# A change to a kernel

A Trainium2 kernel in raw Bass. Each change is traced through the code before it is run; then its result is given, and at the end why.

## The inputs

From the reference program:

~~~python
D_MODEL = 1024
BATCH = 1
SEQ = 512
DEPTH = 2
DEC_BATCH = 8
DEC_SEQ = 8
PAST_LEN = 512
PAGE_SIZE = 128
N_A_LAYERS = DEPTH // 2
N_B_LAYERS = DEPTH - N_A_LAYERS
HGRN_EXPAND = 128
HGRN_HEADS = D_MODEL // HGRN_EXPAND
HGRN_DK = HGRN_EXPAND
HGRN_DV = D_MODEL // HGRN_HEADS
HGRN_FD = HGRN_HEADS * HGRN_DK
HGRN_CHUNK = 64
FOX_HEAD_DIM = 64
FOX_HEADS = D_MODEL // FOX_HEAD_DIM
FOX_SCALE = FOX_HEAD_DIM ** -0.5
Q_BLOCK = 128
D_FF = ((8 * D_MODEL // 3 + 127) // 128) * 128
CONV_W = 3
EPS = 1e-6
kernel_name = "yoco_hgrn2_fox_convffn_step"
~~~

The reference program's inputs, by name, type and shape:

~~~text
x_prompt: float32 [1, 512, 1024]
x_sample: float32 [8, 8, 1024]
cache_k: float32 [40, 128, 16, 64]
cache_v: float32 [40, 128, 16, 64]
cache_logf: float32 [40, 128, 16]
state_hgrn: float32 [1, 8, 8, 128, 128]
state_conv: float32 [2, 8, 2, 2816]
page_table: int32 [8, 4]
norm_mix: float32 [2, 1024]
norm_ffn: float32 [2, 1024]
hgrn_w_in: float32 [1, 1024, 4096]
hgrn_lb_param: float32 [1, 1024]
hgrn_onorm: float32 [1, 128]
hgrn_w_o: float32 [1, 1024, 1024]
kv_norm: float32 [1024]
w_kvf: float32 [1024, 2064]
fox_b_f: float32 [16]
k_norm: float32 [64]
fox_w_qg: float32 [1, 1024, 2048]
q_norm: float32 [1, 64]
fox_w_o: float32 [1, 1024, 1024]
ffn_w_in: float32 [2, 1024, 5632]
ffn_conv_w: float32 [2, 3, 2816]
ffn_conv_b: float32 [2, 2816]
ffn_w_out: float32 [2, 2816, 1024]
~~~

## The kernel

This version passes the check below. Parts that the changes do not touch are left out, as marked.

~~~python
from contextlib import ExitStack
import concourse.bass as bass
from concourse import mybir
F32 = mybir.dt.float32
F32R = mybir.dt.float32r
U8 = mybir.dt.uint8
I32 = mybir.dt.int32
ALU = mybir.AluOpType
ACT = mybir.ActivationFunctionType
AX = mybir.AxisListType
P = 128
SEQ = 512
NSEQ = 8
DSEQ = 8
NS = NSEQ * DSEQ
T = SEQ + NS
HALF = T // 2
DT = 8
FT = 22
HEADS = 8
FOX = 16
CH = 128
NCH = SEQ // CH
PAGES = 4
# ... lines 25 to 34 left out
G_MIX, G_FFN, G_KV, G_ON, G_K, G_Q, G_BF, G_CW, G_CB = 0, 16, 32, 40, 41, 42, 43, 44, 44 + 2 * 3 * FT
# ... lines 36 to 46 left out
def wait(eng, sem, value):
    if isinstance(value, int) and value <= 0:
        return
    eng.wait_ge(sem, value)
def build(nc, d):
    ctx = ExitStack()
    with ctx:
        def sb(name, shape, dt=F32):
            return ctx.enter_context(nc.sbuf_tensor(name, shape, dt))
        def sem(name):
            return ctx.enter_context(nc.semaphore(name))
# ... lines 58 to 64 left out
        ident = sb("ident", [P, P])
# ... lines 66 to 73 left out
        class Region:
            def __init__(self, tag, offset=base):
                self.tag, self.at = tag, offset
            def __call__(self, name, shape, dt=F32, size=4):
# ... lines 78 to 80 left out
                t = nc.alloc_sbuf_tensor_at(f"{self.tag}_{name}", shape, dt, offset=self.at)
                self.at += (n + 63) // 64 * 64
                assert self.at <= end, (self.tag, name, self.at, end)
                return t
        mx = Region("mix")
        oh = mx("oh", [P, DT, T], F32R)
        ol = mx("ol", [P, DT, T], F32R)
        keep = mx("keep", [P, T])
        mean_head = mx("mean_head", [P, P])
        masks = mx("masks", [P, 6, 32], U8, 1); masks32 = mx("masks32", [P, 6 * 32])
        blk = mx("blk", [P, 8])
        fr = mx("fr", [P, T]); fl = mx("fl", [P, T])
        qr = mx("qr", [P, T]); ql = mx("ql", [P, T])
        gr = mx("gr", [P, T]); gl = mx("gl", [P, T]); gate = mx("gate", [P, T])
        kd0 = fr
        fd = mx("fd", [P, 2, T]); k_ = mx("k", [P, 2, T]); q_ = mx("q", [P, 2, T])
        vT = mx("vT", [P, T])
        qd = mx("qd", [P, 2, T]); dk = mx("dk", [P, 564])
        Ad = mx("Ad", [P, NCH + 1, 32])
        A = mx("A", [P, NCH, P]); As = mx("As", [NS, NS])
        V = mx("V", [P, NCH, P]); Vs = mx("Vs", [NS, P]); Vb = mx("Vb", [P, NSEQ, P])
        kT = mx("kT", [P, NCH, P]); kTs = mx("kTs", [P, P])
        S = mx("S", [P, NCH, P])
        S0 = mx("S0", [P, NSEQ, P]); S1 = mx("S1", [P, NSEQ, P])
        orr = mx("orr", [P, T]); og = mx("og", [P, T])
# ... lines 106 to 117 left out
        k_at = kv.at
        KT = kv("KT", [P, DT, T])
        Vt = kv("Vt", [P, NCH, 8 * P])
        Vst = kv("Vst", [P, 8 * P])
        q_at = kv.at
        QT = kv("QT", [P, DT, T])
# ... lines 124 to 136 left out
        assert t1.at <= q_at + DT * T * 4
        t2 = Region("kvu", q_at + DT * T * 4)
        vT2 = t2("vT2", [P, 2, T])
        t3 = Region("dec", x_at)
        Kd = t3("Kd", [P, PAGES, 8 * P])
# ... lines 142 to 148 stand in the diff
        t4 = Region("att")
        Pr = t4("Pr", [P, 2, 2, SEQ])
        PT = t4("PT", [P, 2, 2, NCH, P])
        Vd = t4("Vd", [P, PAGES, 8 * P]); Pd = t4("Pd", [P, T])
        assert t4.at <= base + 2 * DT * T * 4, t4.at - base
        ah = Region("ao", k_at)("ah", [P, DT, T], F32R)
        al = Region("ao", q_at)("al", [P, DT, T], F32R)
        acc = ctx.enter_context(nc.psum_tensor("acc", [P, 2, 2, 512], F32))
        aux = ctx.enter_context(nc.psum_tensor("aux", [P, 4, 512], F32))
# ... lines 158 to 164 stand in the diff
        def unit_free(i, s):
            g = units.index((i, s)) - 2
# ... lines 167 to 173 stand in the diff
        ld_h = [sem(f"ld_h{i}") for i in range(DT)]
        x_hi, x_lo, sq_done, ssq_done = sem("x_hi"), sem("x_lo"), sem("sq_done"), sem("ssq_done")
        norm_ps, ln_done, rms_done = sem("norm_ps"), sem("ln_done"), sem("rms_done")
        setup = sem("setup")
# ... lines 178 to 192 left out
        gq_ok, kr_ok, ksq_ok, km_ps, kln_ok, krk_ok, kn_ok, v2_ok, v2_ps, vt_ok = [sem(n) for n in (
            "gq_ok", "kr_ok", "ksq_ok", "km_ps", "kln_ok", "krk_ok", "kn_ok", "v2_ok", "v2_ps", "vt_ok")]
# ... lines 195 to 197 left out
        msk_ok, sc_ps, mx_ok, ex_ok, rc_ok, pn_ok, t_ps, pt_ok, pv_ps, go_ok = [sem(n) for n in (
            "msk_ok", "sc_ps", "mx_ok", "ex_ok", "rc_ok", "pn_ok", "t_ps", "pt_ok", "pv_ps", "go_ok")]
        cl_ok, cs_dram, b_in, b_ok, kd_in, vd_in, kn_in, qb_ok, d_ps, dmx_ok, dex_ok, dt_ps, dpt_ok, dpv_ps, oc_ok, og_done, og_ps, dgo_ok = [
            sem(n) for n in ("cl_ok", "cs_dram", "b_in", "b_ok", "kd_in", "vd_in", "kn_in", "qb_ok", "d_ps", "dmx_ok", "dex_ok", "dt_ps",
                             "dpt_ok", "dpv_ps", "oc_ok", "og_done", "og_ps", "dgo_ok")]
# ... lines 203 to 218 left out
        def _(sp):
            sp.dma_start(h[:, 0, :], d["x"][0]).then_inc(ld_h[0], 16)
            sp.dma_start(gains[:], d["gains"]).then_inc(ld_gain, 16)
            def load(pos, src, width=1024):
                wait(sp, lo_done, pos.b - RAW + 1)
                sp.dma_start(w_raw[:, pos.slot, 0:width], src).then_inc(w_in[pos.slot], 16)
# ... lines 225 to 232 left out
            sp.dma_start(ident[:], d["consts"][:, C_ID:C_ID + P]).then_inc(ld_const, 16)
# ... lines 234 to 246 left out
            def ffn(layer, b_in, b_out):
                plain(b_in, 2 * FT, d[f"w_fi{layer}"])
                with sp.Fori(0, 2) as i:
                    for m in range(4):
                        for c, kts in enumerate(FO_K):
# ... lines 252 to 260 left out
            for dst, src in ((pair_mean[:], d["consts"][:, C_PAIR:C_PAIR + P]),
# ... lines 262 to 264 left out
                sp.dma_start(dst, src).then_inc(ld_kv, 16)
# ... lines 266 to 277 left out
            def key_pages(n):
                at = [page(n, j) for j in range(PAGES)]
                wait(sp, d_ps, n)
                for j in range(PAGES):
                    sp.dma_start(Kd[:, j, :], row_of(d["cache_k"], at[j])).then_inc(kd_in, 16)
            def value_pages(n):
                at = [page(n, j) for j in range(PAGES)]
                wait(sp, dpv_ps, n)
                for j in range(PAGES):
                    sp.dma_start(Vd[:, j, :], row_of(d["cache_v"], at[j])).then_inc(vd_in, 16)
            def key_bias(n, k):
                wait(sp, mx_ok, 8 * (n - 1))
                sp.dma_start(NC[:, k], d["c_row"][bass.ds(2 * n, 2)].unsqueeze(0).to_broadcast([P, 2, SEQ])).then_inc(cx_in[k], 16)
            def sample_bias(n):
                wait(sp, dmx_ok, n)
                sp.dma_start(B[:], d["c_samp"][bass.ds(FOX * n, FOX)].unsqueeze(1).to_broadcast([FOX, DSEQ, T])).then_inc(b_in, 16)
# ... lines 294 to 299 left out
            sp.dma_start(tri[:], d["att_masks"][:, 0:P]).then_inc(ld_mask, 16)
# ... lines 301 to 327 left out
        def _(act):
# ... lines 329 to 340 left out
            def gain_hi(dst, m, g):
                nc.scalar.activation(tile_of(dst, m), tile_of(h, m), ACT.Copy, scale=col_of(gains, g + m)).then_inc(x_hi, 1)
            def stats(n):
                act.wait_ge(norm_ps, n + 1)
                nc.scalar.activation(halves(sq[:]), aux[:, 0:2, 0:HALF], ACT.Ln, bias=eps[:, 0:1]).then_inc(ln_done, 1)
                act.wait_ge(ln_done, n + 1)
                nc.scalar.activation(rms[:], sq[:], ACT.Exp, scale=-0.5).then_inc(rms_done, 1)
            def softlog(src, dst, ready, done, n, *used):
# ... lines 349 to 351 left out
                nc.scalar.activation(dst[:], src[:], ACT.Abs).then_inc(done, 1)
                act.wait_ge(done, 3 * n + 1)
                nc.scalar.activation(dst[:], dst[:], ACT.Exp, scale=-1.0).then_inc(done, 1)
                act.wait_ge(done, 3 * n + 2)
                nc.scalar.activation(dst[:], dst[:], ACT.Ln, bias=1.0).then_inc(done, 1)
            def forget(t, par):
                act.wait_ge(lf_ok, t + 1)
                wait(act, z_ok, 8 * (t - 1))
                nc.scalar.activation(fd[:, par, :], fl[:], ACT.Exp).then_inc(fd_ok, 1)
            def keys(t, par):
                act.wait_ge(kd0_ok, t + 1)
                wait(act, kT_ps, t - 1)
                nc.scalar.activation(k_[:, par, :], kd0[:], ACT.Exp).then_inc(k_ok, 1)
            def mixer(t, par, front, rec, tail):
# ... lines 366 to 374 left out
                if rec:
                    act.wait_ge(gl_ok, hd + 1)
                    nc.scalar.activation(gl[:], gl[:], ACT.Exp).then_inc(g_sig, 1)
                if tail:
                    act.wait_ge(on_ps, td + 1)
                    nc.scalar.activation(orr[:, 0:SEQ], aux[:, 3, :], ACT.Ln, bias=eps[:, 0:1]).then_inc(oln_ok, 1)
                    nc.scalar.activation(orr[:, SEQ:T], aux[:, 2, 64:64 + NS], ACT.Ln, bias=eps[:, 0:1]).then_inc(oln_ok, 1)
                    act.wait_ge(oln_ok, 2 * td + 2)
                    nc.scalar.activation(orr[:], orr[:], ACT.Exp, scale=-0.5).then_inc(orr_ok, 1)
# ... lines 384 to 386 left out
                if tail:
                    act.wait_ge(ogg_ok, td + 1)
                    nc.scalar.activation(tile_of(oh, td), og[:], ACT.Copy).then_inc(oh_ok, 1)
# ... lines 390 to 394 left out
                if rec:
                    act.wait_ge(vT_ps, hd + 1)
                    nc.scalar.activation(V[:], aux[:, 3, :].rearrange("p (c s) -> p c s", c=NCH), ACT.Copy).then_inc(v_ok, 1)
                    nc.scalar.activation(Vs[:], aux[0:NS, 2, 0:P], ACT.Copy).then_inc(v_ok, 1)
                    act.wait_ge(kT_ps, hd + 1)
                    nc.scalar.activation(kT[:], aux[:, 3, :].rearrange("p (c s) -> p c s", c=NCH), ACT.Copy).then_inc(kT_ok, 1)
                    nc.scalar.activation(kTs[0:NS, :], aux[0:NS, 2, 0:P], ACT.Copy).then_inc(kT_ok, 1)
                if front:
                    act.wait_ge(ql_ok, t + 1)
                    nc.scalar.activation(ql[:], ql[:], ACT.Exp).then_inc(q_sig, 1)
# ... lines 405 to 423 left out
            def stage0():
# ... lines 425 to 432 left out
                nc.scalar.activation(ql[:], ql[:], ACT.Exp).then_inc(q_sig, 1)
# ... lines 434 to 440 left out
            def ffn(layer, b_in, b_out, g_next, n_norm, h_base, s_base):
# ... lines 442 to 449 left out
                def pair(k, i):
# ... lines 451 to 454 left out
                    for dst, src in ((a_[:, 0:SEQ], u[:, 2:2 + SEQ]),
                                     (a_[:, SEQ:T].rearrange("p (n t) -> p n t", n=NSEQ),
                                      u[:, 2 + SEQ:UW].rearrange("p (n t) -> p n t", n=NSEQ)[:, :, 2:])):
                        nc.scalar.activation(dst, src, ACT.Identity, scale=col_of(gains, cw + 2 * FT + f),
                                             bias=col_of(gains, G_CB + FT * layer + f)).then_inc(c0_ok, 1)
# ... lines 460 to 464 left out
                    nc.scalar.activation(tile_of(gh, f), sil[:], ACT.Copy).then_inc(gh_ok, 1)
# ... lines 466 to 489 left out
            def key_norm(src, p, n, split=None):
                act.wait_ge(kr_ok, n + 1)
                nc.scalar.activation(sq[:], tile_of(src, p), ACT.Square).then_inc(ksq_ok, 1)
# ... lines 493 to 495 left out
                nc.scalar.activation(halves(sq[:]), aux[:, 0:2, 0:HALF], ACT.Ln, bias=eps[:, 0:1]).then_inc(kln_ok, 1)
                wait(act, kn_ok, n)
                act.wait_ge(kln_ok, n + 1)
                nc.scalar.activation(sq[:], sq[:], ACT.Exp, scale=-0.5).then_inc(krk_ok, 1)
            def value_out(p, n):
                act.wait_ge(v2_ps, n + 1)
                nc.scalar.activation(Vt[:, :, bass.ds(P * p, P)], aux[:, 3, :].rearrange("p (c s) -> p c s", c=NCH), ACT.Copy)\
                    .then_inc(vt_ok, 1)
                nc.scalar.activation(Vst[0:NS, bass.ds(P * p, P)], aux[0:NS, 2, 0:P], ACT.Copy).then_inc(vt_ok, 1)
# ... lines 505 to 509 left out
            nc.scalar.activation(fe[:], fe[:], ACT.Exp, scale=-1.0).then_inc(fe_t, 1)
            act.wait_ge(fe_t, 2)
            nc.scalar.activation(fe[:], fe[:], ACT.Ln, bias=1.0).then_inc(fe_t, 1)
            def kv_pair(k, p, i, step, first):
# ... lines 514 to 518 left out
                key_norm(KT, p, p)
# ... lines 520 to 524 left out
            def gate_log_of(p):
# ... lines 526 to 529 left out
                nc.scalar.activation(gate_log[:], gate_log[:], ACT.Exp, scale=-1.0).then_inc(gx_t, 1)
                act.wait_ge(gx_t, 3 * p + 2)
                nc.scalar.activation(gate_log[:], gate_log[:], ACT.Ln, bias=1.0).then_inc(gx_t, 1)
            def gate_exp(p):
                act.wait_ge(rms_done, 3)
                act.wait_ge(gx_ls, p + 1)
                nc.scalar.activation(tile_of(GT, p), tile_of(GT, p), ACT.Exp).then_inc(gt_ok, 1)
            def qg_pair(k, p, i, step, last=False):
# ... lines 538 to 541 left out
                key_norm(QT, p, p + 8, None if last else Pos(B_QG + 3 + 2 * k, i, step))
# ... lines 543 to 548 left out
                qg_pair(0, 2 * i, i, 4)
                qg_pair(1, 2 * i + 1, i, 4)
            qg_pair(0, 6, 3, 4)
            qg_pair(1, 7, 3, 4, True)
# ... lines 553 to 569 stand in the diff
                    nc.scalar.activation(halves(Pd[:]), acc[:, unit_bank(n, 4), :, 0:HALF], ACT.Exp, scale=-1.0, bias=dm[:, 0:1],
                                         accum_out=dm[:, 1:2]).then_inc(dex_ok, 1)
                def sample_copy(n):
                    act.wait_ge(dt_ps, n + 1)
                    wait(act, dpv_ps, n)
                    nc.scalar.activation(PTd[:, 0:PAGES, :], aux[:, 0, :].rearrange("p (c s) -> p c s", c=PAGES), ACT.Copy)\
                        .then_inc(dpt_ok, 1)
                    nc.scalar.activation(PTd[0:NS, PAGES, :], aux[0:NS, 1, 0:P], ACT.Copy).then_inc(dpt_ok, 1)
                def gated_hi(p):
                    act.wait_ge(go_ok, p + 1)
# ... lines 580 to 600 stand in the diff
                        act.wait_ge(k_out[0], 64)
                        act.wait_ge(k_out[1], 64)
                    gated_hi(i - 1)
# ... lines 604 to 617 stand in the diff
                    act.wait_ge(dgo_ok, NSEQ)
                    nc.scalar.activation(ah[:, :, SEQ:T], GT[:, :, SEQ:T], ACT.Copy).then_inc(ah_ok, 1)
            for i in range(NSEQ + 1):
                att(i)
            ffn(1, B_FI1, B_FO1, None, 3, 16, 24)
        @block.vector
        def _(dve):
# ... lines 625 to 633 left out
            def scaled(dst, b, tp, done):
                dve.wait_ge(block_done, b + 1)
                nc.vector.tensor_tensor(halves(dst), acc[:, tp, :, 0:HALF], halves(rms[:]), ALU.mult).then_inc(done, 1)
# ... lines 637 to 640 left out
            def grow(hd, rp, j):
# ... lines 642 to 649 left out
                nc.vector.tensor_tensor(kv[:, :, 0, :], kv[:, :, 0, :], dm_[:, :, 1:2].to_broadcast([P, n, m]), ALU.mult)
                nc.vector.tensor_tensor(qv[:, :, 1, :], qv[:, :, 1, :], dm_[:, :, 0:1].to_broadcast([P, n, m]), ALU.mult)\
# ... lines 652 to 658 left out
            def take(hd, g):
# ... lines 660 to 662 left out
                if g < 6:
                    n = NCH + (g < 4)
                    at = 160 if g == 1 else 0
                    nc.vector.copy_predicated(Ad[:, 0:n, :], masks[:, g:g + 1, :].to_broadcast([P, n, 32]),
                                              aux[:, 1, at:at + 32 * n].rearrange("p (c s) -> p c s", c=n)).then_inc(gram_used, 1)
                elif g == 6:
                    for x in (0, 2):
                        r = slice(32 * x, 32 * x + 32)
                        tc = nc.vector.tensor_copy(A[r, :, 32 * x + 32:32 * x + 64],
                                                   aux[r, 1, 0:P].rearrange("p (c s) -> p c s", c=NCH))
                    tc.then_inc(gram_used, 1)
                else:
                    nc.vector.tensor_copy(A[0:64, :, 64:128], aux[0:64, 1, 0:256].rearrange("p (c s) -> p c s", c=NCH))\
                        .then_inc(gram_used, 1)
            def diagonal_blocks(hd):
                dve.wait_ge(gram_used, 8 * hd + 6)
                wait(dve, o_ps, hd)
                for x in range(4):
                    r = slice(32 * x, 32 * x + 32)
                    nc.vector.tensor_copy(A[r, :, r], Ad[r, 0:NCH, :])
                for x in range(2):
                    r = slice(32 * x, 32 * x + 32)
                    tc = nc.vector.tensor_copy(As[r, r], Ad[r, NCH, :])
                tc.then_inc(a_ok, 1)
            def mixer(t, par, front, rec, tail):
                hd, rp, td = t - 1, 1 - par, t - 2
                b0 = 4 * t
                def new_state(c):
# ... lines 691 to 693 left out
                    nc.vector.tensor_tensor(s1, s1, aux[:, 2, :].rearrange("p (n v) -> p n v", n=4), ALU.add)\
# ... lines 695 to 768 left out
                if rec:
# ... lines 770 to 774 left out
                    for c in range(1, NCH):
                        dve.wait_ge(s_step, 4 * hd + c)
                        nc.vector.scalar_tensor_tensor(out=S[:, c], in0=S[:, c - 1],
                                                       scalar=decay(rp, CH)[:, c:c + 1],
                                                       in1=dv[:, c], op0=ALU.mult, op1=ALU.add).then_inc(s_step, 1)
# ... lines 780 to 812 left out
            def ffn(layer, b_in, b_out, g_next, n_norm, h_base, x_base, t_in, t_out):
# ... lines 814 to 823 left out
                def pair(k, i):
# ... lines 825 to 842 left out
                    at = a_[:, SEQ:T].rearrange("p (n t) -> p n t", n=NSEQ)
                    for j in (1, 0):
# ... lines 845 to 847 left out
                        nc.vector.scalar_tensor_tensor(out=at, in0=us[:, :, j:j + DSEQ], scalar=w, in1=at,
                                                       op0=ALU.mult, op1=ALU.add).then_inc(c2_ok, 1)
# ... lines 850 to 854 left out
                    nc.vector.tensor_tensor(halves(sil[:]), acc[:, 1 - tp, :, 0:HALF], halves(sil[:]), ALU.mult).then_inc(prod_ok, 1)
# ... lines 856 to 881 left out
            def key_gain(dst, p, n, g):
                dve.wait_ge(krk_ok, n + 1)
                nc.vector.scalar_tensor_tensor(out=tile_of(dst, p), in0=tile_of(dst, p), scalar=g, in1=sq[:],
                                               op0=ALU.mult, op1=ALU.mult).then_inc(kn_ok, 1)
# ... lines 886 to 891 left out
            nc.vector.tensor_tensor(halves(fx[:]), acc[0:FOX, T_KV % 2, :, 0:HALF], halves(rms[0:FOX, :]), ALU.mult).then_inc(fx_ok, 1)
            dve.wait_ge(fx_ok, 1)
            nc.vector.sem_inc(evac, 1)
            nc.vector.tensor_scalar(fx[:], fx[:], gains[0:FOX, G_BF:G_BF + 1], None, ALU.add).then_inc(fb_ok, 1)
# ... lines 896 to 900 left out
            nc.vector.tensor_tensor_scan(c16[:], keep_c[0:FOX, :], fx[:], 0.0, ALU.mult, ALU.add).then_inc(c16_ok, 1)
            dve.wait_ge(c16_ok, 1)
            nc.vector.tensor_scalar(c16n[:], c16[:, 0:SEQ], -1.0, None, ALU.mult).then_inc(cl_ok, 1)
            def kv_pair(k, p, i, step, first):
# ... lines 905 to 907 left out
                key_raw(KT, p, p, b, (T_KV + 1) % 2)
# ... lines 909 to 915 left out
                key_gain(KT, p, p, gains[:, G_K:G_K + 1])
# ... lines 917 to 924 left out
            nc.vector.tensor_tensor_scan(C[:, 0:SEQ], keep_c[:, 0:SEQ], CL[:], 0.0, ALU.mult, ALU.add).then_inc(c_scan, 1)
            dve.wait_ge(c_scan, 1)
            nc.vector.tensor_scalar(C[:, SEQ:T], C[:, SEQ:T], C[:, SEQ - 1:SEQ], None, ALU.add).then_inc(c_ok, 1)
# ... lines 928 to 930 left out
            def qg_pair(k, p, i, step, last=False):
# ... lines 932 to 939 left out
                key_raw(QT, p, p + 8, b, T_QG % 2)
# ... lines 941 to 946 left out
                key_gain(QT, p, p + 8, gq[:, 0:1])
                if not last:
                    gate_logsig(p)
            def gate_logsig(p):
                dve.wait_ge(gx_t, 3 * p + 3)
                g = tile_of(GT, p)
                nc.vector.scalar_tensor_tensor(out=g, in0=g, scalar=0.0, in1=gate_log[:], op0=ALU.min, op1=ALU.subtract)\
                    .then_inc(gx_ls, 1)
# ... lines 955 to 957 left out
                qg_pair(0, 2 * i, i, 4)
                qg_pair(1, 2 * i + 1, i, 4)
            qg_pair(0, 6, 3, 4)
            qg_pair(1, 7, 3, 4, True)
# ... lines 962 to 980 stand in the diff
                    dve.wait_ge(b_ok, n + 1)
                    nc.vector.sem_inc(taking, 1)
                    sc = acc[:, unit_bank(n, 4), :, 0:HALF]
# ... lines 984 to 990 stand in the diff
                def gated_lo(p):
                    dve.wait_ge(ah_ok, p + 1)
                    nc.vector.tensor_tensor(al[:, p, 0:SEQ], GT[:, p, 0:SEQ], ah[:, p, 0:SEQ].bitcast(F32), ALU.subtract)\
                        .then_inc(al_ok, 1)
                def own_heads(n):
                    dve.wait_ge(dex_ok, n + 1)
                    nc.vector.reciprocal(dr[:], dm[:, 1:2]).then_inc(oc_ok, 1)
# ... lines 998 to 1002 left out
                    nc.vector.tensor_scalar(Og[:], O2_ps[:, 0:P], oc[:, 0:1], None, ALU.mult).then_inc(og_done, 1)
                    dve.wait_ge(og_done, 2 * n + 1)
                    nc.vector.scalar_tensor_tensor(out=Og[:], in0=O2_ps[:, P:2 * P], scalar=oc[:, 1:2], in1=Og[:],
                                                   op0=ALU.mult, op1=ALU.add).then_inc(og_done, 1)
                def gate_sample(n):
                    dve.wait_ge(og_ps, n + 1)
                    dve.wait_ge(gt_ok, 8)
                    for a in range(2):
                        r = slice(64 * a, 64 * a + 64)
                        g = GT[r, :, SEQ + DSEQ * n:SEQ + DSEQ * n + DSEQ]
                        o = O2_ps[r, 2 * P:3 * P].rearrange("p (k c) -> p k c", c=16)[:, :, 8 * a:8 * a + 8]
                        last = nc.vector.tensor_tensor(g, o, g, ALU.mult)
                    last.then_inc(dgo_ok, 1)
# ... lines 1016 to 1055 stand in the diff
                    nc.vector.tensor_tensor(al[:, :, SEQ:T], GT[:, :, SEQ:T], ah[:, :, SEQ:T].bitcast(F32), ALU.subtract)\
                        .then_inc(al_ok, 1)
            for i in range(NSEQ + 1):
                att(i)
            ffn(1, B_FI1, B_FO1, None, 3, 16, 32, T_FI1, T_FO1)
        @block.gpsimd
        def _(pool):
            def add_square(n, src=sq):
                pool.wait_ge(sq_done, n + 1)
                nc.gpsimd.tensor_tensor(ssq[:], ssq[:], src[:], ALU.add).then_inc(ssq_done, 1)
# ... lines 1066 to 1073 left out
            def mixer(t, par, front, rec, tail):
# ... lines 1075 to 1087 left out
                if tail:
                    pool.wait_ge(s_step, 4 * td + 4)
                    pool.dma_start(row_of(d["hgrn_p"], td), S[:, NCH - 1]).then_inc(s_out, 16)
# ... lines 1091 to 1093 left out
                if rec:
# ... lines 1095 to 1098 left out
                    nc.gpsimd.tensor_tensor(S1[:], S0[:], e.to_broadcast([P, NSEQ, P]), ALU.mult).then_inc(s0_mul, 1)
# ... lines 1100 to 1102 left out
                if rec:
                    pool.wait_ge(v_ok, 2 * hd + 2)
                    wait(pool, s1_ps, 2 * hd)
                    nc.gpsimd.tensor_tensor(Vb[0:NS], Vs[:].unsqueeze(1).to_broadcast([NS, NSEQ, P]),
                                            blk[0:NS, :].unsqueeze(2).to_broadcast([NS, NSEQ, P]), ALU.mult).then_inc(vb_ok, 1)
# ... lines 1108 to 1155 left out
            def kv_pair(k, p):
                pool.wait_ge(v2_ok, p + 1)
                pool.dma_start(row_of(d["v_out"], p), vT2[:, k, :]).then_inc(v_out[k], 16)
                pool.wait_ge(kn_ok, p + 1)
                pool.dma_start(row_of(d["k_out"], p), tile_of(KT, p)).then_inc(k_out[k], 16)
# ... lines 1161 to 1164 left out
            for to, src in ((0, C[:, 0:256]), (256, C[:, SEQ:T]), (256 + NS, C[:, 256:SEQ])):
                pool.dma_start(d["c_samp"][:, to:to + src.shape[1]], src).then_inc(cs_dram, 16)
            pool.wait_ge(block_done, B_QG)
            nc.gpsimd.memset(Qb[:], 0.0).then_inc(kn_in, 1)
            nc.gpsimd.memset(PTd[:], 0.0).then_inc(kn_in, 1)
            pool.wait_ge(ld_mask, 48)
            pool.wait_ge(kn_in, 2)
# ... lines 1172 to 1181 stand in the diff
                    qs = QT[:, :, SEQ + DSEQ * i:SEQ + DSEQ * i + DSEQ].rearrange("p (g e) t -> p g e t", e=2)[:, :, e, :]
                    qb = Qb[:].rearrange("p (g c) -> p g c", c=64)[:, :, 48 * e:48 * e + 16].rearrange("p g (a t) -> p g a t", a=2)
                    nc.gpsimd.tensor_tensor(qb, qs.unsqueeze(2).to_broadcast([P, 4, 2, DSEQ]),
                                            half_col[:].unsqueeze(1).unsqueeze(3).to_broadcast([P, 4, 2, DSEQ]), ALU.mult)\
                        .then_inc(qb_ok, 1)
            def own_mask(i):
                pool.wait_ge(b_in, 16 * i + 16)
# ... lines 1189 to 1200 stand in the diff
                pool.wait_ge(h_ok, 24 + m + 1)
                pool.dma_start(d["y"][m], h[:, m, :]).then_inc(y_out, 16)
            pool.wait_ge(y_out, 16 * DT)
            pool.wait_ge(out_cst, 32)
# ... lines 1205 to 1209 left out
        def _(pe):
            def gemm(pos, tile, tp, kts, rh, rl, first=True, last=True, wait_x=None, mid=None, j0=0, part=False, hfs=(0, 1)):
# ... lines 1212 to 1215 left out
                for j, kt in enumerate(kts):
                    if wait_x is not None:
                        pe.wait_ge(wait_x[0], wait_x[1] + kt + 1)
                    for n, (W, X) in enumerate(((w_hi, rl), (w_lo, rh), (w_hi, rh))):
                        for hf in hfs:
                            mm = nc.tensor.matmul(acc[:, tp, hf, 0:HALF], W[:, sp_, 128 * (j0 + j):128 * (j0 + j) + 128],
# ... lines 1222 to 1224 left out
                    if mid is not None and j in mid:
                        mid[j]()
                if not part:
                    mm.then_inc(block_done, 1)
            def norm(n, n_ssq):
                pe.wait_ge(ssq_done, n_ssq)
                for hf in range(2):
                    mm = nc.tensor.matmul(aux[:, hf, 0:HALF], mean_all[:], ssq[:, HALF * hf:HALF * hf + HALF],
                                          start=True, stop=True)
                mm.then_inc(norm_ps, 1)
            def gram(hd, rp, g):
# ... lines 1236 to 1241 left out
                if g < 6:
                    at = 160 if g == 1 else 0
                    for c in range(NCH + (g < 4)):
                        for x in range(4):
                            r, s = slice(32 * x, 32 * x + 32), CH * c + 32 * (x if c < NCH else x % 2)
                            mm = nc.tensor.matmul(aux[r, 1, at + 32 * c:at + 32 * c + 32], lhs[:, s:s + 32], rhs[:, s:s + 32],
                                                  start=True, stop=True, tile_position=(0, 32 * x))
                else:
                    m = 32 * (g - 5)
                    for c in range(NCH):
                        for x in ((0, 2) if g == 6 else (0, 1)):
                            r, s = slice(32 * x, 32 * x + 32), CH * c + 32 * x
                            q = CH * c + (s % CH // m) * m + m
                            mm = nc.tensor.matmul(aux[r, 1, m * c:m * c + m], lhs[:, s:s + 32], rhs[:, q:q + m],
                                                  start=True, stop=True, tile_position=(0, 32 * x))
                mm.then_inc(gram_ps, 1)
            def turn(src):
                for c in range(NCH):
                    nc.tensor.transpose(aux[:, 3, CH * c:CH * c + CH], src[:, CH * c:CH * c + CH], ident[:])
                return nc.tensor.transpose(aux[0:NS, 2, 0:P], src[:, SEQ:T], ident[:])
            def mixer(t, par, front, rec, tail):
# ... lines 1263 to 1275 left out
                def ds():
                    pe.wait_ge(kT_ok, 2 * hd + 2)
                    for c in range(NCH):
                        mm = nc.tensor.matmul(aux[:, 3, CH * c:CH * c + CH], kT[:, c], V[:, c], start=True, stop=True)
                    mm.then_inc(ds_ps, 1)
                def outs():
# ... lines 1282 to 1287 left out
                    for c in range(NCH):
# ... lines 1289 to 1318 left out
                for k, mid in enumerate(quarters):
                    if front:
                        gemm(Pos(k, t, 4), 4 * t + k, k % 2, range(DT), xh, xl,
                             mid={j: (lambda steps=steps: run(steps)) for j, steps in mid.items()})
                    elif isinstance(t, int) and t == HEADS and k < 2:
                        gemm(Pos(B_WO0 + k), T_WO0 + k, k, range(HEADS - 2), oh, ol, last=False, wait_x=(ol_ok, 0), part=True,
                             mid={j: (lambda steps=steps: run(steps)) for j, steps in mid.items()})
                        for j, steps in mid.items():
                            if j >= HEADS - 2:
                                run(steps)
                    elif isinstance(t, int) and t == HEADS + 1 and k < 2:
                        gemm(Pos(B_WO0 + k), T_WO0 + k, k, range(HEADS - 2, HEADS - 1), oh, ol, first=False, last=False,
                             wait_x=(ol_ok, 0), j0=HEADS - 2, part=True)
                        for steps in mid.values():
                            run(steps)
                    else:
                        for steps in mid.values():
# ... lines 1336 to 1348 left out
            def ffn(layer, b_in, b_out, t_in, t_out, x_base, n_norm, n_ssq, rh, rl):
# ... lines 1350 to 1364 left out
                with pe.Fori(0, 2) as i:
                    for m in range(4):
                        for c, kts in enumerate(FO_K):
# ... lines 1368 to 1374 left out
            def key_mean(n):
                pe.wait_ge(ksq_ok, n + 1)
                for hf in range(2):
                    mm = nc.tensor.matmul(aux[:, hf, 0:HALF], pair_mean[:], sq[:, HALF * hf:HALF * hf + HALF], start=True, stop=True)
                mm.then_inc(km_ps, 1)
# ... lines 1380 to 1401 left out
            def qg_pair(k, p, i, step):
# ... lines 1403 to 1406 left out
                gemm(Pos(B_QG + 1 + 2 * k, i, step), T_QG + 1 + 2 * p, (T_QG + 1) % 2, range(DT), x2h, x2l,
                     mid={5: lambda: key_mean(p + 8)})
            qg_pair(0, 0, 0, 4)
            qg_pair(1, 1, 0, 4)
            with pe.Fori(1, 4) as i:
# ... lines 1412 to 1442 stand in the diff
                pe.wait_ge(kd_in, 64 * n + 64)
                pe.wait_ge(qb_ok, 2 * n + 2)
                for hf in range(2):
                    for new in range(2):
                        for e in range(2):
                            for g in range(4):
                                p, r = 2 * g + e, slice(32 * g, 32 * g + 32)
                                if new:
                                    c, keys = 256 - 256 * hf, KT[:, p, SEQ + 32 * hf:SEQ + 32 * hf + 32]
                                else:
                                    c, keys = 32 * hf, Kd[:, 2 * hf:2 * hf + 2, P * p:P * p + P]
                                mm = nc.tensor.matmul(acc[r, unit_bank(n, 4), hf, c:c + 256 - 224 * new],
                                                      Qb[:, 32 * p:32 * p + 32], keys, start=(e == 0), stop=(e == 1),
                                                      tile_position=(0, 32 * g))
# ... lines 1457 to 1463 stand in the diff
                nc.tensor.transpose(aux[0:NS, 1, 0:P], Pd[:, 256:256 + NS], ident[:]).then_inc(dt_ps, 1)
            def sample_out(n):
                pe.wait_ge(dpt_ok, 2 * n + 2)
                pe.wait_ge(vd_in, 64 * n + 64)
                wait(pe, dgo_ok, n)
                for j in range(PAGES + 1):
                    for g in range(4):
                        r, c = slice(32 * g, 32 * g + 32), slice(256 * g, 256 * g + 256)
                        v = Vd[:, j, c] if j < PAGES else Vst[:, c]
                        mm = nc.tensor.matmul(O2_ps[r, 0:256], PTd[:, j, r], v, start=(j == 0), stop=(j == PAGES),
                                              tile_position=(0, 32 * g))
                mm.then_inc(dpv_ps, 1)
            def sample_turn(n):
# ... lines 1477 to 1487 stand in the diff
                turns(i, 0)
                score(i, 2)
                if prev:
                    sample_turn_p(i - 1)
# ... lines 1492 to 1518 stand in the diff
            ffn(1, B_FI1, B_FO1, T_FI1, T_FO1, 32, 3, 32, ah, al)
def consts():
    import numpy as np
# ... lines 1522 to 1537 left out
    for j, w in enumerate(LEVELS):
# ... lines 1539 to 1620 left out
~~~

## The check

Each version is built for the chip and then run in the instruction-level simulator with its race detector on. The run must end, and the outputs must be finite and agree with the reference within bounds. A version can fail by a data race, a semaphore race, a deadlock, NaN or inf, wrong values, a read of memory that it has not written, or a refusal by the build. The simulator fills memory that was never written with NaN and refuses most reads of bytes that still belong to an earlier tile. The race detector takes semaphore waits and drains, with what follows from them, as order. Queue order serves between TensorE's matmuls and transposes, except in the row-tile case below; on another engine it does not order a compute instruction's write after an earlier compute instruction's read, whatever the distance. It also counts as data races, when nothing orders them, two engines on one PSUM bank and 32-partition quadrant, reads included; two matmuls from different row tiles of one tiling mode into one bank and quadrant; and two Pool instructions in which different Q7 cores both read or both write the same 16 partitions, the cores being counted from each operand's start partition. A wait on an engine's compute instruction covers its earlier compute instructions. Most reads of SBUF or PSUM bytes last written under another tensor's name are refused, padding included.

## Change 1, to the kernel above

~~~diff
--- before.py
+++ after.py
@@ -142,7 +142,7 @@
         NC = t3("NC", [P, 2, 2, SEQ])
         own = t3("own", [P, NSEQ, NS]); tri = t3("tri", [P, P])
         Qb = t3("Qb", [P, 8 * 32]); PTd = t3("PTd", [P, PAGES + 1, P])
-        Og = t3("Og", [P, P]); B = t3("B", [P, T])
+        Og = t3("Og", [P, P]); B = t3("B", [P, T]); NC0 = t3("NC0", [P, 2, P])
         nm = t3("nm", [P, 8]); rs = t3("rs", [P, 8]); rr = t3("rr", [P, 8])
         dm = t3("dm", [P, 2]); dr = t3("dr", [P, 1]); oc = t3("oc", [P, 2])
         assert t3.at <= x_at + 2 * DT * T * 4
@@ -158,7 +158,7 @@
         O_ps, O2_ps = aux[:, 2], aux[:, 3]
         units = []
         for i in range(NSEQ):
-            units += [(i, 0)] + ([(i - 1, 4)] if i else []) + [(i, 1), (i, 2), (i, 3)]
+            units += [(i, 0)] + ([(i - 1, 4)] if i else []) + [(i, 1), (i, 2)]
         units.append((NSEQ - 1, 4))
         def unit_bank(i, s):
             return (units.index((i, s)) + 1) % 2
@@ -167,7 +167,9 @@
             if g < 0:
                 return evac, T_WO1 + 1 + g
             j, r = units[g]
-            return (dex_ok, j + 1) if r == 4 else (ex_ok, 8 * j + 2 * r + 2)
+            return (dex_ok, j + 1) if r == 4 else (ex_ok, 8 * j + (2, 4, 8)[r])
+        def tile_at(s):
+            return (0, 0, 0, 2 * P)[s]
         w_in = [sem(f"w_in{i}") for i in range(RAW)]
         hi_done, lo_done, block_done, evac = sem("hi_done"), sem("lo_done"), sem("block_done"), sem("evac")
         ld_const, ld_gain, ld_mask = sem("ld_const"), sem("ld_gain"), sem("ld_mask")
@@ -553,17 +555,22 @@
             def att(i):
                 cur, prev = i < NSEQ, i > 0
                 def ex(s, a):
-                    x, w = 2 * s + a, P * (NCH - s)
+                    x, w, n, at = 2 * s + a, P * (NCH - s), 3 * i + min(s, 2), tile_at(s)
                     act.wait_ge(mx_ok, 8 * i + x + 1)
-                    wait(act, t_ps, 8 * i + x - 3)
-                    nc.scalar.activation(Pr[:, s % 2, a, 0:w], acc[:, unit_bank(i, s), a, 0:w], ACT.Exp, scale=-1.0,
-                                         bias=nm[:, x:x + 1], accum_out=rs[:, x:x + 1]).then_inc(ex_ok, 1)
-                def tcopy(s, a):
-                    n = NCH - s
-                    act.wait_ge(t_ps, 8 * i + 2 * s + a + 1)
-                    wait(act, pv_ps, 4 * i + s - 1)
-                    nc.scalar.activation(PT[:, s % 2, a, 0:n, :], aux[:, a, 0:P * n].rearrange("p (c s) -> p c s", c=n), ACT.Copy)\
-                        .then_inc(pt_ok, 1)
+                    wait(act, t_ps, 2 * n - 2)
+                    nc.scalar.activation(Pr[:, n % 2, a, at:at + w], acc[:, unit_bank(i, min(s, 2)), a, at:at + w], ACT.Exp,
+                                         scale=-1.0, bias=nm[:, x:x + 1], accum_out=rs[:, x:x + 1]).then_inc(ex_ok, 1)
+                def tcopy(j, s, a):
+                    n = 3 * j + s
+                    act.wait_ge(t_ps, 2 * n + a + 1)
+                    wait(act, pv_ps, n - 1)
+                    if s < 2:
+                        c = NCH - s
+                        to, src = PT[:, n % 2, a, 0:c, :], aux[:, a, 0:P * c].rearrange("p (c s) -> p c s", c=c)
+                    else:
+                        to = PT[:, n % 2, :, 0:2, :] if a == 0 else PT[:, n % 2, :, 2:3, :]
+                        src = aux[:, a, 0:2 * P * (2 - a)].rearrange("p (b c s) -> p b c s", b=2, s=P)
+                    nc.scalar.activation(to, src, ACT.Copy).then_inc(pt_ok, 1)
                 def sample_exp(n):
                     act.wait_ge(dmx_ok, n + 1)
                     wait(act, dt_ps, n)
@@ -580,21 +587,25 @@
                     nc.scalar.activation(ah[:, p, 0:SEQ], GT[:, p, 0:SEQ], ACT.Copy).then_inc(ah_ok, 1)
                 if cur:
                     ex(0, 0)
+                if prev:
+                    tcopy(i - 1, 2, 0)
+                if cur:
                     ex(0, 1)
+                if prev:
+                    tcopy(i - 1, 2, 1)
+                if cur:
                     if prev:
                         sample_exp(i - 1)
                     else:
                         gate_log_of(7)
-                    tcopy(0, 0)
-                    tcopy(0, 1)
+                    tcopy(i, 0, 0)
+                    tcopy(i, 0, 1)
                     ex(1, 0)
-                    ex(1, 1)
                 if prev:
                     sample_copy(i - 1)
                 if cur:
-                    tcopy(1, 0)
+                    ex(1, 1)
                     ex(2, 0)
-                    tcopy(1, 1)
                     ex(2, 1)
                 if prev:
                     if i == 1:
@@ -604,14 +615,12 @@
                 else:
                     gate_exp(7)
                 if cur:
-                    tcopy(2, 0)
                     ex(3, 0)
-                    tcopy(2, 1)
+                    tcopy(i, 1, 0)
+                    tcopy(i, 1, 1)
                     ex(3, 1)
                     if not prev:
                         hi(Pos(B_WO1 + 1))
-                    tcopy(3, 0)
-                    tcopy(3, 1)
                 if i == NSEQ - 1:
                     sample_exp(i)
                 if not cur:
@@ -962,19 +971,21 @@
             def att(i):
                 cur, prev = i < NSEQ, i > 0
                 def mx(s, a):
-                    x, w = 2 * s + a, P * (NCH - s)
-                    dve.wait_ge(sc_ps, 4 * i + s + 1)
-                    dve.wait_ge(msk_ok, 4 * i + s + 1)
+                    x, w, at = 2 * s + a, P * (NCH - s), tile_at(s)
+                    dve.wait_ge(sc_ps, 3 * i + min(s, 2) + 1)
+                    dve.wait_ge(msk_ok, 4 * i + (1, 3, 4, 4)[s])
                     nc.vector.sem_inc(taking, 1)
-                    sc = acc[:, unit_bank(i, s), a, 0:w]
-                    nc.vector.tensor_tensor_reduce(out=sc, in0=sc, in1=NC[:, i % 2, a, 0:w], scale=-1.0, scalar=3.0e38,
+                    sc = acc[:, unit_bank(i, min(s, 2)), a, at:at + w]
+                    bias = NC[:, i % 2, a, 0:w] if s < 3 else NC0[:, a, :]
+                    nc.vector.tensor_tensor_reduce(out=sc, in0=sc, in1=bias, scale=-1.0, scalar=3.0e38,
                                                    op0=ALU.add, op1=ALU.min, accum_out=nm[:, x:x + 1]).then_inc(mx_ok, 1)
+                def inverse(x0, x1):
+                    dve.wait_ge(ex_ok, 8 * i + x1)
+                    nc.vector.reciprocal(rr[:, x0:x1], rs[:, x0:x1]).then_inc(rc_ok, 1)
                 def scale_p(s, a):
-                    x, w = 2 * s + a, P * (NCH - s)
-                    dve.wait_ge(ex_ok, 8 * i + x + 1)
-                    nc.vector.reciprocal(rr[:, x:x + 1], rs[:, x:x + 1]).then_inc(rc_ok, 1)
-                    dve.wait_ge(rc_ok, 8 * i + x + 1)
-                    pr = Pr[:, s % 2, a, 0:w]
+                    x, w, n, at = 2 * s + a, P * (NCH - s), 3 * i + min(s, 2), tile_at(s)
+                    dve.wait_ge(rc_ok, 4 * i + (1, 2, 3, 3, 4, 4, 4, 4)[x])
+                    pr = Pr[:, n % 2, a, at:at + w]
                     nc.vector.tensor_scalar(pr, pr, rr[:, x:x + 1], None, ALU.mult).then_inc(pn_ok, 1)
                 def sample_max(n):
                     dve.wait_ge(d_ps, n + 1)
@@ -984,7 +995,7 @@
                     nc.vector.tensor_tensor_reduce(out=sc, in0=sc, in1=halves(B[:]), scale=-1.0, scalar=3.0e38,
                                                    op0=ALU.add, op1=ALU.min, accum_out=dm[:, 0:1]).then_inc(dmx_ok, 1)
                 def gate_prompt(p):
-                    dve.wait_ge(pv_ps, 4 * p + 4)
+                    dve.wait_ge(pv_ps, 3 * p + 3)
                     dve.wait_ge(gt_ok, p + 1)
                     g = GT[:, p, 0:SEQ]
                     nc.vector.tensor_tensor(g, O_ps, g, ALU.mult).then_inc(go_ok, 1)
@@ -1016,40 +1027,40 @@
                 if cur:
                     mx(0, 0)
                     mx(0, 1)
+                    inverse(0, 1)
                     scale_p(0, 0)
-                    scale_p(0, 1)
                     if prev:
                         sample_max(i - 1)
+                    inverse(1, 2)
+                    scale_p(0, 1)
+                if prev:
+                    gate_prompt(i - 1)
+                if cur:
                     mx(1, 0)
                     mx(1, 1)
-                    scale_p(1, 0)
-                if prev:
-                    gate_prompt(i - 1)
-                else:
-                    gate_logsig(7)
-                if cur:
-                    scale_p(1, 1)
+                    if not prev:
+                        gate_logsig(7)
                 if i > 1:
                     gate_sample(i - 2)
                 if cur:
                     mx(2, 0)
                     mx(2, 1)
-                    scale_p(2, 0)
-                    scale_p(2, 1)
+                    mx(3, 0)
+                    inverse(2, 4)
+                    scale_p(1, 0)
+                    scale_p(1, 1)
+                    mx(3, 1)
                 if prev:
                     gated_lo(i - 1)
-                if cur:
-                    mx(3, 0)
-                    mx(3, 1)
-                if prev:
                     own_heads(i - 1)
                 else:
                     lo(Pos(B_WO1 + 1))
-                if cur:
-                    scale_p(3, 0)
-                    scale_p(3, 1)
                 if i == NSEQ - 1:
                     sample_max(i)
+                if cur:
+                    inverse(4, 8)
+                    for x in range(4, 8):
+                        scale_p(x // 2, x % 2)
                 if not cur:
                     gate_sample(i - 1)
                     dve.wait_ge(ah_ok, DT + 1)
@@ -1172,10 +1183,13 @@
             def mask(i, s):
                 if s == 0:
                     pool.wait_ge(cx_in[i % 2], 16 * (i // 2) + 16)
+                elif s < 3:
+                    pool.wait_ge(mx_ok, 8 * i + 2 * s)
                 else:
-                    pool.wait_ge(mx_ok, 8 * i + 2 * s)
+                    wait(pool, mx_ok, 8 * i)
                 c = NC[:, i % 2, :, P * (3 - s):P * (3 - s) + P]
-                nc.gpsimd.tensor_tensor(c, c, tri[:].unsqueeze(1).to_broadcast([P, 2, P]), ALU.add).then_inc(msk_ok, 1)
+                nc.gpsimd.tensor_tensor(c if s < 3 else NC0[:], c, tri[:].unsqueeze(1).to_broadcast([P, 2, P]), ALU.add)\
+                    .then_inc(msk_ok, 1)
             def sample_queries(i):
                 wait(pool, d_ps, i)
                 for e in range(2):
@@ -1189,12 +1203,12 @@
                 nc.gpsimd.tensor_tensor(B[:, 256:256 + NS], B[:, 256:256 + NS], own[:, i], ALU.add).then_inc(b_ok, 1)
             for i in range(NSEQ):
                 mask(i, 0)
+                mask(i, 3)
                 mask(i, 1)
                 if i == 0:
                     pool.wait_ge(kn_ok, 16)
                 sample_queries(i)
                 mask(i, 2)
-                mask(i, 3)
                 own_mask(i)
             ffn(1, B_FI1, False, 24)
             for m in range(DT):
@@ -1412,31 +1426,40 @@
                 qg_pair(0, 2 * i, i, 4)
                 qg_pair(1, 2 * i + 1, i, 4)
             def score(i, s):
-                w, q = P * (NCH - s), P * (NCH - 1 - s)
                 pe.wait_ge(*unit_free(i, s))
-                for a in range(2):
-                    r = slice(64 * a, 64 * a + 64)
-                    mm = nc.tensor.matmul(acc[:, unit_bank(i, s), a, 0:w], QT[r, i, q:q + P], KT[r, i, 0:w],
-                                          start=True, stop=True, tile_position=(64 * a, 0))
+                for x in (s,) if s < 2 else (2, 3):
+                    w, q, at = P * (NCH - x), P * (NCH - 1 - x), tile_at(x)
+                    for a in range(2):
+                        r = slice(64 * a, 64 * a + 64)
+                        mm = nc.tensor.matmul(acc[:, unit_bank(i, s), a, at:at + w], QT[r, i, q:q + P], KT[r, i, 0:w],
+                                              start=True, stop=True, tile_position=(64 * a, 0))
                 mm.then_inc(sc_ps, 1)
             def turns(i, s):
-                for a in range(2):
-                    pe.wait_ge(pn_ok, 8 * i + 2 * s + a + 1)
-                    wait(pe, pt_ok, 8 * i + 2 * s + a - 1)
+                n = 3 * i + s
+                for b in range(2):
+                    pe.wait_ge(pn_ok, 8 * i + (2 * s + b + 1 if s < 2 else 6 + 2 * b))
+                    wait(pe, pt_ok, 2 * n + b - 1)
                     if s == 1:
-                        wait(pe, dpt_ok, 2 * i - 1 + a)
-                    for j in range(NCH - s):
-                        mm = nc.tensor.transpose(aux[:, a, P * j:P * j + P], Pr[:, s % 2, a, P * j:P * j + P], ident[:])
+                        wait(pe, dpt_ok, 2 * i - 1 + b)
+                    if s < 2:
+                        parts = [(b, P * j) for j in range(NCH - s)]
+                    else:
+                        parts = [(a, 2 * P * b + P * j) for a in range(2) for j in range(2 - b)]
+                    for j, (a, at) in enumerate(parts):
+                        mm = nc.tensor.transpose(aux[:, b, P * j:P * j + P], Pr[:, n % 2, a, at:at + P], ident[:])
                     mm.then_inc(t_ps, 1)
             def pv(i, s):
-                q = P * (NCH - 1 - s)
-                pe.wait_ge(pt_ok, 8 * i + 2 * s + 2)
+                n = 3 * i + s
+                pe.wait_ge(pt_ok, 2 * n + 2)
                 if s == 0:
                     wait(pe, go_ok, i)
-                for j in range(NCH - s):
-                    for a in range(2):
-                        mm = nc.tensor.matmul(aux[64 * a:64 * a + 64, 2, q:q + P], Vt[:, j, P * i + 64 * a:P * i + 64 * a + 64],
-                                              PT[:, s % 2, a, j, :], start=(j == 0), stop=(j == NCH - 1 - s), tile_position=(0, 64 * a))
+                for x in (s,) if s < 2 else (2, 3):
+                    q = P * (NCH - 1 - x)
+                    for j in range(NCH - x):
+                        for a in range(2):
+                            mm = nc.tensor.matmul(aux[64 * a:64 * a + 64, 2, q:q + P],
+                                                  Vt[:, j, P * i + 64 * a:P * i + 64 * a + 64], PT[:, n % 2, a, j + 2 * (x == 3), :],
+                                                  start=(j == 0), stop=(j == NCH - 1 - x), tile_position=(0, 64 * a))
                 mm.then_inc(pv_ps, 1)
             def sample_scores(n):
                 pe.wait_ge(*unit_free(n, 4))
@@ -1457,7 +1480,7 @@
                 mm.then_inc(d_ps, 1)
             def sample_turn_p(n):
                 pe.wait_ge(dex_ok, n + 1)
-                pe.wait_ge(pt_ok, min(8 * n + 10, 8 * NSEQ))
+                pe.wait_ge(pt_ok, min(6 * n + 8, 6 * NSEQ))
                 for j in range(PAGES):
                     at = P * j + NS * (j // 2)
                     nc.tensor.transpose(aux[:, 0, P * j:P * j + P], Pd[:, at:at + P], ident[:])
@@ -1477,11 +1500,10 @@
                 pe.wait_ge(og_done, 2 * n + 2)
                 nc.tensor.transpose(O2_ps[:, 2 * P:3 * P], Og[:], ident[:]).then_inc(og_ps, 1)
             def att(i):
-                prev = i > 0
-                score(i, 0)
+                prev, more = i > 0, i < NSEQ - 1
                 if prev:
                     sample_scores(i - 1)
-                    pv(i - 1, 3)
+                    pv(i - 1, 2)
                 score(i, 1)
                 if not prev:
                     pe.wait_ge(kln_ok, 16)
@@ -1492,27 +1514,30 @@
                 else:
                     pe.wait_ge(vt_ok, 16)
                 pv(i, 0)
-                turns(i, 1)
-                score(i, 3)
                 if prev:
                     sample_out(i - 1)
+                turns(i, 1)
+                if more:
+                    pe.wait_ge(kn_ok, 16)
+                    score(i + 1, 0)
+                else:
+                    sample_scores(i)
                 pv(i, 1)
-                turns(i, 2)
-                if i == NSEQ - 1:
-                    sample_scores(i)
-                pv(i, 2)
-                turns(i, 3)
-                if prev:
-                    sample_turn(i - 1)
+                if more:
+                    turns(i, 2)
+                    if prev:
+                        sample_turn(i - 1)
             pe.wait_ge(kn_ok, 9)
-            att(0)
-            pe.wait_ge(kn_ok, 16)
-            for i in range(1, NSEQ):
+            score(0, 0)
+            for i in range(NSEQ):
                 att(i)
             e = NSEQ - 1
+            def end_turns():
+                turns(e, 2)
+                sample_turn(e - 1)
             pe.wait_ge(ex_ok, 8 * NSEQ)
             gemm(Pos(B_WO1), T_WO1, T_WO1 % 2, range(DT), ah, al, wait_x=(al_ok, 0), part=True, hfs=(0,),
-                 mid={1: lambda: pv(e, 3), 4: lambda: sample_turn_p(e)})
+                 mid={0: end_turns, 2: lambda: pv(e, 2), 4: lambda: sample_turn_p(e)})
             pe.wait_ge(dex_ok, NSEQ)
             gemm(Pos(B_WO1 + 1), T_WO1 + 1, (T_WO1 + 1) % 2, range(DT), ah, al, part=True, hfs=(0,),
                  mid={0: lambda: sample_out(e), 4: lambda: sample_turn(e)})
~~~

### Trace

1. The hunks, in order:
   - `t3` gains `NC0` [P,2,P].
   - `units` drops `(i, 3)`. `unit_free` maps r to ex_ok 8j+2, 8j+4 and 8j+8. `tile_at` puts s=3 at column 256.
   - ACT: `ex` addresses the shared unit. `tcopy` takes (j, s, a), with s=2 carrying both small tiles. The order of the calls changes.
   - DVE: `mx` uses min(s,2), offset `at`, and `NC0` for s=3. The reciprocals are batched in `inverse` and counted by rc_ok. `gate_prompt` waits on pv_ps 3p+3. The order changes.
   - Pool: `mask(i,3)` comes second and writes `NC0`.
   - PE: `score`, `turns` and `pv` merge s=2 and s=3. `score(i+1,0)` moves into `att(i)`. The tail gemm's `mid` changes.

2. Space for `NC0`. In bytes: Kd 16384, NC 8192, own 2048, tri 512, Qb 1024, PTd 2560, Og 512, B 2304, NC0 1024, and six small tiles at 64 each = 384. The sum is 34944. The assertion allows 2\*8\*576\*4 = 36864, so it holds.

3. Unit numbering. Indices are (0,0)=0, (0,1)=1, (0,2)=2, and for i≥1 (i,0)=4i-1, (i-1,4)=4i, (i,1)=4i+1, (i,2)=4i+2, with (7,4)=31.
   - PE issues score(0,0), score(0,1), score(0,2), score(1,0), sample_scores(0), score(1,1), score(1,2), which is the same order.
   - (1,0) waits for (0,1): ex_ok 4. (0,4) waits for (0,2): ex_ok 8. (1,2) waits for (0,4): dex_ok 1. (7,4) waits for index 29, (7,1): ex_ok 60.
   - The last unit's parity, (31+1)%2=0, equals the old (39+1)%2=0, so the WO1 tiles keep their banks.
   - Reuse is sound.

4. Masks. Could `mx` read an unmasked bias? msk_ok counts s=0 at 4i+1, s=3 at 4i+2, s=1 at 4i+3 and s=2 at 4i+4; `mx` waits on (1,3,4,4), which matches. `mask(i,3)` reads raw NC columns 0:128, which no other mask writes, and writes NC0 after mx_ok 8i, when every `mx` of i-1 is done. `key_bias` reloads the slot only after mx_ok 8(n-1). The `mx` increments behind that count follow msk_ok, so the Pool read is covered too.

5. Turn and copy indices.
   - For s=2, b=0 transposes (a0,0), (a0,128), (a1,0), (a1,128) into aux bank 0; b=1 transposes (a0,256), (a1,256) into bank 1.
   - `tcopy` sends these to PT chunks 0:2 and 2:3 of both heads. `pv` reads chunk j for x=2 and j+2 for x=3. The shapes [P,2,2,128] and [P,2,1,128] agree.
   - turns(i,2) waits on pt_ok 6i+3 and 6i+4, which are tcopy(i,1,0) and tcopy(i,1,1). `ex` into Pr slot n%2 waits on t_ps 2n-2, the end of turn n-2. Both close.

6. Waits across engines, i=0 then i=1.
   - PE turns(0,1) needs pn_ok 4, which follows ex_ok 4; ACT reaches ex(1,1) with t_ps 2 required.
   - ACT's tcopy(0,1,0) needs t_ps 3, and the DVE scales feeding it come before mx(3,1). ex(3,1) then gives ex_ok 8, `inverse(4, 8)` runs, and turns(0,2) gets pn_ok 6 and 8.
   - In att(1), ex(0,0) needs mx_ok 9, DVE needs sc_ps 4, and score(1,0) was issued in att(0). pv(0,2) needs pt_ok 6 from the tcopy calls after ex(0,0).
   - sample_scores(0) needs ex_ok 8, and sample_turn_p(0) needs pt_ok 8.
   - In the tail, end_turns needs pn_ok 64, pv(7,2) runs at j=2, and al_ok 8 is needed only at kt=7.
   - No cycle shows. The SP order for page loads lies in lines left out.

7. rr rewrites. `inverse(0,1)` at i waits ex_ok 8i+1, and ex(0,0) waits t_ps 6i-2, which follows pn_ok 8(i-1)+4. The earlier reads of rr column 0 are therefore ordered.

8. TensorE on the merged score unit. `acc` is [P,2,2,512] F32, so acc[:, u, a] is exactly one 2 KiB bank. Scores x=2 and x=3 of head a both come from row tile 64a into bank a, and head 1 uses the other bank. No two row tiles meet in a bank. `start=True` for x=3 clears bits and not data, and nothing accumulates there.

9. DVE against ACT on that same unit. Tiles s=2 (columns 0:256) and s=3 (columns 256:384) of head a now share one bank. Is the DVE pass on s=3 kept apart from the ACT pass on s=2?
   - DVE issues mx(2,0), mx(2,1), mx(3,0). For i=0 these are mx_ok 5, 6, 7. u = unit_bank(0,2) = (2+1)%2 = 1, and mx(3,0) reads and writes acc[:,1,0,256:384].
   - mx(3,0) waits only on `sc_ps` ≥ 3 and `msk_ok` ≥ 4, both already needed by mx(2,0). Neither includes an `ex_ok`. The first ex_ok wait after it is `inverse(2, 4)`, at ex_ok 4.
   - ACT's ex(2,0) waits for mx_ok 5 and t_ps 2, then reads acc[:,1,0,0:256]. It does not wait for mx_ok 7.
   - Nothing orders ex(2,0) against mx(3,0): both touch bank (1,0) over all four quadrants, on different engines.

10. Does a longer path order them? mask(0,2) gives msk_ok 4 after mx_ok 4, and score(0,2) gives sc_ps 3 after ex_ok 2. Neither passes through ex(2,0), which is ex_ok 5. In the other direction ex(2,0) depends on the fifth maximum, not the seventh. The pair stays open.

11. The second head. mx(3,1) follows the `inverse(2, 4)` wait at ex_ok 4 and the two scales, which wait on rc_ok. ex(2,1) is ex_ok 6 and waits for mx_ok 6, while mx(3,1) is mx_ok 8. Bank (1,1) is open in the same way. At i=1, unit (1,2) has bank (6+1)%2=1 and the same counts shifted by 8; i=7 repeats it.

12. Disjoint columns do not help. The Trainium skill's page on PSUM says that two engines on one bank and quadrant collide whatever the address, reads included, and that guarding must go by bank. The check counts such a pair as a data race.

13. Weighing. Units, masks, indices, space and the visible waits close. The unordered DVE/ACT pair on the merged score bank occurs in every one of the eight iterations, first at i=0, and rests wholly on printed waits. The forecast is a data race, as a PSUM bank conflict between mx(3,a) and ex(2,a).

Verdict before the run: it fails with a data race (chance of passing: 5 in 100).

### Result

The version failed with a data race.

~~~text
PsumBankConflict: PSUM bank conflict (core 0): Activation READ(acc) and the earlier DVE WRITE(acc) both use PSUM bank 2, partitions 0-31, and nothing orders them: the earlier instruction is DVE instruction #912 and engine Activation is only synchronized with DVE instructions through #909.
Prior Instruction I-4861 : DVE TENSOR_TENSOR_REDUCE_ADD_MIN out=[dt.float32@acc_set+1280:[[2048, 128], [1, 128]], dt.float32@dec_nm_119_set+6:[[8, 128], [1, 1]]] in=[dt.float32@acc_set+1280:[[2048, 128], [1, 128]], dt.float32@dec_NC0_118_set:[[256, 128], [1, 128]], 300000000000000000000000000000000000000, -1] isa_opcode=174 verify=True op_name=TENSOR_TENSOR_REDUCE_ADD_MIN rd1_en=True subdim=0 shape=CustomDveShape.TTSS imm2=0.0 row=1 perf_max=0 stateful=False 
Current Instruction I-2733 : ACT Activation wait:S[t_ps]>=2 out=[dt.float32@att_Pr_125_set:[[2048, 128], [1, 256]], dt.float32@dec_rs_120_set+4:[[8, 128], [1, 1]]] in=[dt.float32@acc_set+1024:[[2048, 128], [1, 256]], dt.float32@dec_nm_119_set+4:[[8, 128], [1, 1]], -1, 0] func=ActivationFunctionType.Exp  update:S[ex_ok]++1
~~~

## Trying a fix

Step 9 found it: DVE instruction #912 is mx(3,0) at acc offset 1280, the reading Activation is ex(2,0) at 1024, which is covered only through #909; step 11's second head is equally open. Each ex(2,a) must wait for mx(3,a), the last maximum in its bank.

~~~diff
--- before.py
+++ after.py
@@ -557,5 +557,5 @@
                 def ex(s, a):
                     x, w, n, at = 2 * s + a, P * (NCH - s), 3 * i + min(s, 2), tile_at(s)
-                    act.wait_ge(mx_ok, 8 * i + x + 1)
+                    act.wait_ge(mx_ok, 8 * i + (x + 1 if s < 2 else 7 + a))
                     wait(act, t_ps, 2 * n - 2)
                     nc.scalar.activation(Pr[:, n % 2, a, at:at + w], acc[:, unit_bank(i, min(s, 2)), a, at:at + w], ACT.Exp,
~~~

For s=2 the counts become 8i+7 and 8i+8, exactly mx(3,0) and mx(3,1); for s=3 they stay the same. The new risk is a cycle: mx(3,1) needs ex_ok 8i+4, but ex(1,1) precedes both delayed activations, and score and mask counts are already available. No count or space changes. A second fault hidden behind the first, likely in left-out lines if anywhere, remains the main doubt. Chance of passing: 84 in 100.

The patched version passed the check.

The run confirms the patch: the check passes, though the patched version was not run on a chip. It cures the fault, because each `ex(2,a)` now waits for `mx(3,a)`, the last DVE access to its bank. It also holds `ex(2,0)` behind `mx(2,1)`, and `ex(2,1)` behind `mx(3,0)`, `inverse(2, 4)` and the scales of tile 1, since those come earlier in DVE's order; the merged unit, `NC0` and the batched `inverse` stay. An order either way meets the rule: `mx(3,a)` waiting for `ex(2,a)` would order the pair too, so the try's "must" is too strong. The message named head 0 alone; head 1 rests on the printed waits, and no run tested its half separately.

## Why change 1 failed

The rule is that two engines on one PSUM bank and quadrant need an order, whichever columns they touch. It stands in the check and in the Trainium skill's PSUM page. Before the change, tile 3 had its own unit in the other bank, so a wait for a tile's own maximum was enough. That page measures mostly wrong data in colliding reads and status 1004 on trn2, so a run on a chip would be harmed when the two overlap; neither version was run on one.

The trace in hindsight. The forecast was right, and its cause is the reported one. Steps 9 and 10 decided it: the pair was found from the printed waits, and the indirect paths were closed, since sc_ps 3 follows only ex_ok 2 and msk_ok 4 only mx_ok 4.

Step 6 left the SP page order to unprinted lines; the pass shows only that the patched version met no deadlock there in the simulator.

To carry over. When two tiles are merged into one PSUM bank, check that any two accesses by different engines to the same bank and 32-partition quadrant are ordered one way or the other, whichever tile or columns they touch.
